# A change to a kernel

A Trainium2 kernel in raw Bass. Each change is traced through the code before it is run; then its result is given, and at the end why.

## The inputs

From the reference program:

~~~python
D_MODEL = 2048
BATCH = 1
SEQ = 256
DEPTH = 1
POOL_WIDTH = D_MODEL // 2
POOL_WINDOWS = (2, 4, 8, 16)
POOL_GROUP = POOL_WIDTH // len(POOL_WINDOWS)
LRU_WIDTH = D_MODEL // 2
LRU_HEADS = 8
LRU_HEAD_DIM = LRU_WIDTH // LRU_HEADS
CONV_WIDTH = 4
LRU_C = 8.0
MIX_WIDTH = POOL_WIDTH + LRU_WIDTH
IN_PROJ_WIDTH = POOL_WIDTH + 2 * LRU_WIDTH
PEER_HEADS = 8
PEER_N_KEYS = 128
PEER_N_EXPERTS = PEER_N_KEYS * PEER_N_KEYS
PEER_D_KEY = 256
PEER_HALF = PEER_D_KEY // 2
PEER_TOPK = 16
PEER_CHUNK = 128
EPS = 1e-6
CHUNK = 64
Q_BLOCK = 128
SB_HEADS = 8
SB_HEAD_DIM = 128
D_SB = SB_HEADS * SB_HEAD_DIM
D_CONV = D_MODEL // 2
CONV_WIDTH_2 = 31
D_FF = 4 * D_MODEL
IN_SPLITS = (D_SB, D_SB, D_SB, D_CONV, D_CONV, D_MODEL, D_MODEL)
D_IN = sum(IN_SPLITS)
_drawn_inputs = setup_inputs
def setup_inputs(seed=0):
    out = dict(first_inputs(seed))
    for name, value in second_inputs(seed + 1).items():
        if name != "x":
            out[name + "_2"] = value
    return out
def setup_inputs(seed=0):
    import zlib
    import numpy as np
    out = dict(_drawn_inputs(seed))
    spreads = {}
    factors = {'pool_b': 3.428,
     'gate_a_b': 22.026,
     'gate_x_b': 21.4,
     'g_pre_mix_2': 3.081,
     'g_conv_ln_2': 46.533,
     'b_conv_ln_2': 44.447,
     'g_post_mix_2': 10.321,
     'g_pre_mlp_2': 32.573,
     'g_post_mlp_2': 62.31,
     'b_in_2': 4.02,
     'b_dw_2': 5.443}
    for name, (base, spread) in spreads.items():
        noise = np.random.default_rng([zlib.crc32(name.encode()), seed]).standard_normal(out[name].shape)
        drawn = base * np.exp(spread * noise) if base else spread * noise
        out[name] = __import__('jax').numpy.asarray(drawn.astype(out[name].dtype))
    for name, factor in factors.items():
        out[name] = (out[name] * factor).astype(out[name].dtype)
    return out
~~~

## The kernel

This version passes the check below. Parts that the changes do not touch are left out, as marked.

~~~python
from contextlib import ExitStack
import concourse.bass as bass
from concourse import mybir
from concourse.alu_op_type import AluOpType as ALU
F32 = mybir.dt.float32
F32R = mybir.dt.float32r
BF16 = mybir.dt.bfloat16
U32 = mybir.dt.uint32
ACT = mybir.ActivationFunctionType
AX = mybir.AxisListType
T = 256
NRAW = 8
NW = 7
# ... lines 14 to 23 left out
CI, CTRI, CONE, CIOTA, CRC, CEND = 0, 128, 256, 384, 512, 576
N = 544
LX, PL, GT, OT, WQ = 0, 8, 16, 24, 40
KEPT = 8
UB = [56 + 16 * c for c in range(KEPT)] + [56 + 32 * c for c in range(KEPT, 8)]
VB = [56 + 16 * KEPT + 16 * c for c in range(KEPT)] + [b + 16 for b in UB[KEPT:]]
F0, SG, MG, YO = 312, 352, 384, 400
# ... lines 31 to 37 stand in the diff
def stage_of(u):
    if u < PL:
        return "lx", u, 0
    if u < GT:
        return "pl", u - PL, 0
    if u < OT:
        return "gt", u - GT, 0
    if u < WQ:
        return "ot", u - OT, 0
    if u < UB[0]:
# ... lines 48 to 63 left out
    c, j = divmod(u - M0, 32)
    return ("up", j, c) if j < 16 else ("dn", j - 16, c)
STAGE = [stage_of(u) for u in range(N)]
HALVES = []
for _u in range(N):
    if _u in GROUPS:
        HALVES += [(_u + _n, _p) for _p in range(2) for _n in range(GROUPS[_u])]
    elif _u not in INSIDE:
        HALVES += [(_u, 0), (_u, 1)]
NH = len(HALVES)
# ... lines 74 to 80 stand in the diff
for _u in range(N):
    _n[_u in SCALE_V] += STAGE[_u][0] in ("lx", "pl", "gt", "wq", "u", "gb", "ga", "qkv", "sg")
    SCALED.append(_n[_u in SCALE_V])
TSQ = []
_n = 0
for _u in range(N):
    TSQ.append(_n)
    _n += {"gt": 1, "ot": 1, "wq": 1, "u": 1, "gb": 1, "ga": 1, "qkv": 1, "sg": 1, "mg": 2, "up": 1}.get(STAGE[_u][0], 0)
    if _u == F0 - 1:
        NORM_TS = _n
        _n += 1
MIX = ((0, 1), (1, 2), (2, 4), (4, 6), (6, 8), (8, 10), (10, 12), (12, 14), (14, 16))
MIX_POOL = (4, 7)
MIX_DVE = [n for n in range(len(MIX)) if n not in MIX_POOL]
# ... lines 95 to 105 stand in the diff
ROUTE_AT = {61: ((0, 0),), 62: ((1, 0), (2, 0), (3, 0)), 63: ((0, 1), (1, 1)), 64: ((2, 1), (3, 1), (0, 2)),
            65: ((1, 2), (2, 2), (3, 2)), 66: ((0, 3),), 67: ((1, 3), (2, 3), (3, 3))}
INPUT_AT = {9: (0, 1, 2), 11: (3,)}
BETA_AT = {13: (0,), 15: (1,), 17: (2,), 18: (3,)}
SCAN_AT = {16: (0,), 17: (1,), 18: (2, 3), 19: (4, 5), 20: (6, 7)}
# ... lines 111 to 116 stand in the diff
    if _u >= WQ + 6 and _u % 2 == 0:
        CAND_AT[(_u - WQ - 6) // 2] = len(TOP_AT) + len(CAND_AT)
    if _u == WQ + 4:
# ... lines 120 to 122 left out
AT0 = [F0 + 10 * a + 11 for a in range(4)]
AT_PE, AT_ACT, AT_DVE, AT_POOL = (1, 7, 10), (2, 3, 9, 11), (2, 4, 8), (5, 8)
PAIRED = list(range(F0 + 1, F0 + 5)) + [a + t + 1 for a in AT0 for t in AT_PE] + [SG + 21, SG + 25]
PHASED += [F0 + 5] + [a + t + 2 for a in AT0 for t in (1, 7)] + [AT0[3] + 12, SG + 22, SG + 26]
# ... lines 127 to 134 left out
def build(nc, ins, out):
    ctx = ExitStack()
    with ctx:
# ... lines 138 to 141 left out
        def sem(name):
            return ctx.enter_context(nc.semaphore(name))
# ... lines 144 to 152 left out
        raw, lo = [wts[i][f"raw{i}"] for i in range(NRAW)], [wts[i][f"lo{i}"] for i in range(NRAW)]
        hi = [sb(f"hi{i}", [128, 8, 128], F32R) for i in range(NW)]
        ZA = sb("ZA", [128, 16, 512], F32R)
        X = sb("X", [128, 16, T])
# ... lines 157 to 196 left out
        acc, tQ = [sb(f"acc{i}", [128, T]) for i in range(2)], [sb(f"tQ{i}", [128, T]) for i in range(2)]
        tcol = sb("tcol", [128, 2])
        tA = [sb(f"tA{i}", [128, T]) for i in range(3)]
        tS = [sb(f"tS{i}", [128, T]) for i in range(4)]
        GB = [ps(f"G{i}") for i in range(4)]
        MB = [ps(f"M{i}") for i in range(4)]
        scr = nc.dram_tensor("g_scratch", [128 * 128 * T, 1], F32, kind="Internal").ap()
        hscr = nc.dram_tensor("h_scratch", [KEPT - 2, 128, 16 * T], F32, kind="Internal").ap()
        ident, tri, ones, iota = (con[:, c:c + 128] for c in (CI, CTRI, CONE, CIOTA))
        iota16 = con[:, CIOTA:CIOTA + 16]
        ZB, Y, S1, O, CV, A1, Gc = zb["ZB"], ry["Y"], zb["S1"], ry["O"], ry["CV"], rr["A1"], rr["Gc"]
# ... lines 208 to 218 left out
        def C(name, i=0):
            return col[:, COL0[name] + i:COL0[name] + i + 1]
        def over(r, n):
            return r[:, :].unsqueeze(1).broadcast_to([128, n, T])
        s_raw = [sem(f"s_raw{i}") for i in range(NRAW)]
        s_x = [sem(f"s_x{i}") for i in range(4)]
        s_g1, s_con, s_gw, s_poolw, s_keys, s_mn = (
            sem(n) for n in ("s_g1", "s_con", "s_gw", "s_poolw", "s_keys", "s_mn"))
        s_gz, s_ixa, s_idx = (sem(n) for n in ("s_gz", "s_ixa", "s_idx"))
        s_sc = [sem("s_sc0"), sem("s_sc1")]
        s_hs = [sem(f"s_hs{i}") for i in range(4)]
        s_hr = [sem("s_hr0"), sem("s_hr1")]
# ... lines 231 to 238 stand in the diff
        s_fo, s_pad, s_gpp, s_sqx, s_fs = (
            sem(n) for n in ("s_fo", "s_pad", "s_gpp", "s_sqx", "s_fs"))
        s_spa, s_spd, s_cv, s_gate, s_sg, s_dec, s_sq, s_b0, s_b1, s_scan, s_gel, s_gm = (
            sem(n) for n in ("s_spa", "s_spd", "s_cv", "s_gate", "s_sg", "s_dec", "s_sq", "s_b0", "s_b1", "s_scan", "s_gel", "s_gm"))
        s_tail, s_pmm, s_pd = sem("s_tail"), sem("s_pmm"), sem("s_pd")
        s_xa = sem("s_xa")
# ... lines 245 to 252 stand in the diff
            sem(n) for n in ("s_ucp", "s_sgl", "s_glu", "s_dw", "s_qkv", "s_vtm", "s_vt", "s_qk", "s_zt", "s_spx", "s_spm1", "s_spk", "s_trm", "s_tri", "s_msk", "s_ex", "s_avm", "s_av"))
        s_sig, s_lns, s_lnu, s_lnc, s_lnq, s_lnt, s_lnx, s_sgm, s_sil = (
            sem(n) for n in ("s_sig", "s_lns", "s_lnu", "s_lnc", "s_lnq", "s_lnt", "s_lnx", "s_sgm", "s_sil"))
        s_mg, s_u, s_yg, s_pmd, s_pmp, s_rsd, s_rsp, s_rsq, s_rss, s_rn = (
            sem(n) for n in ("s_mg", "s_u", "s_yg", "s_pmd", "s_pmp", "s_rsd", "s_rsp", "s_rsq", "s_rss", "s_rn"))
        s_rl, s_dy, s_yd, s_last, s_fm, s_fd, s_fp = (
            sem(n) for n in ("s_rl", "s_dy", "s_yd", "s_last", "s_fm", "s_fd", "s_fp"))
        def weights(u, p):
            st, i, c = STAGE[u]
            ks = range(8 * p, 8 * p + 8)
            if st == "lx":
                return ins["w_in"][8 + i, p], ZA, ks
            if st == "pl":
                return ins["w_in"][2 * POOL_G[i // 2] + i % 2, p], ZA, ks
            if st == "gt":
                return ins["w_in"][16 + i, p], ZA, ks
            if st == "ot":
                return ins["w_out"][i, p], ZB, ks if p else OUT_ORDER
            if st == "wq":
                return ins["wq"][i, p], ZA, ks
# ... lines 273 to 279 stand in the diff
                return ins["w_in2"][24 + i, p], ZA, ks
            if st == "qkv":
                return ins["w_in2"][8 * c + i, p], ZA, ks
            if st == "sg":
                return ins["w_in2"][40 + 16 * c + i, p], ZA, ks
            if st == "mg":
                return ins["w_sc"][i, p], ZB, ks
            if st == "yo":
                return ins["w_o"][i, p], ZA, ks
            if st == "up":
                return ins["w_up"][16 * c + i, p], ZA, ks
            return ins["w_down"][i, 2 * c + p], ZB, ks
        def scaled(u):
            return (s_scv if u in SCALE_V else s_scl), SCALED[u]
        def low_of(b):
            return b + 1 - sum(BANK[w] < b for w in NARROW)
        def mixed(n):
            a, b = MIX[n]
            if n in MIX_POOL:
                return U2[:, a:b, :]
            return MB[(1, 2, 0)[MIX_DVE.index(n) % 3]][:, 0:256 * (b - a)].rearrange("p (k t) -> p k t", k=b - a)
# ... lines 301 to 306 stand in the diff
        def sync_program(sp_):
            for h, (u, p) in enumerate(HALVES):
                if h == 3:
# ... lines 310 to 316 stand in the diff
                else:
                    sp_.wait_ge(s_fd, OUT_D.index(n) + 1)
                sp_.dma_start(out[:, 2 * n:2 * n + 2, :], X[:, 2 * n:2 * n + 2, :]).then_inc(s_out, 16)
            sp_.wait_ge(s_out, 128)
        def tensor_program(pe):
            def operand_ready(u, k):
                st, i, c = STAGE[u]
                if u == LX:
                    pe.wait_ge(s_zx, k + 1)
                elif u == OT and k < 8:
                    pe.wait_ge(s_zp, OUT_ORDER.index(k) + 1)
                elif u == OT:
# ... lines 329 to 338 stand in the diff
                    pe.wait_ge(s_zo, k + 1)
                elif u == MG:
                    pe.wait_ge(s_zc, k - 7)
                elif u == YO:
                    pe.wait_ge(s_zm, k + 1)
                elif u == M0:
                    pe.wait_ge(s_zr, MIX_OF[k] + 1)
                elif u in DNB:
                    pe.wait_ge(s_zf, 16 * c + k + 1)
            def weights_ready(h):
                pe.wait_ge(s_lo, h + 1)
# ... lines 350 to 355 stand in the diff
                if u in NARROW:
                    pe.matmul(G[:, 0:256], w, Z[:, k, 0:256], start=first, stop=False, skip_group_check=True)
                    pe.matmul(G[:, 0:256], w, Z[:, k, 256:512], start=False, stop=False, skip_group_check=True)
                else:
                    pe.matmul(G[:, 0:512], w, Z[:, k, :], start=first, stop=False, skip_group_check=True)
            def rest(u, p, n, k, G, last):
                m = pe.matmul(G[:, 0:256], lo[POS[u][p] % NRAW][:, k % 8, :], weights(u, p)[1][:, k, 0:256], start=False,
                              stop=last, skip_group_check=True)
                if n == 7:
                    m.then_inc(s_mm, 1)
# ... lines 366 to 372 left out
            def half(u, p):
# ... lines 374 to 378 left out
                ks = list(enumerate(weights(u, p)[2]))
                x = 0
                for step in rhythm(u, p):
                    for n, k in ks[x:x + step]:
                        operand_ready(u, k)
                        if n == 0:
                            pe.wait_ge(s_hi, POS[u][p] + 1)
                        high(u, p, k, GB[b % 4], n == 0 and start)
                    if x == 0:
                        weights_ready(POS[u][p])
# ... lines 389 to 400 stand in the diff
                                weights_ready(POS[w][p])
                            product(w, p, n, k, GB[BANK[w] % 4], p == 0 and n == 0, p == 1 and n == 7)
            def total(m, a, b=None, sem_a=None, sem_b=None):
                pe.wait_ge(*sem_a)
                t = pe.matmul(MB[m][:, 0:256], ones, a[:, :], start=True, stop=b is None, skip_group_check=True)
                if b is not None:
                    pe.wait_ge(*sem_b)
                    t = pe.matmul(MB[m][:, 0:256], ones, b[:, :], start=False, stop=True, skip_group_check=True)
                return t
            def gates(j):
                M = MB[(j + 1) % 4]
# ... lines 412 to 417 left out
                pe.matmul(M[:, 256:512], ry["gxw"][:, j, :], XC[:, j, :], start=True, stop=True,
                          skip_group_check=True).then_inc(s_gate, 1)
# ... lines 420 to 430 left out
            def scores(i):
                M, S = MB[(14 + i) % 4], tS[TSQ[WQ + i] % 4]
# ... lines 433 to 443 left out
            def attention(a, step):
                h0 = 2 * a
                if step == 0:
# ... lines 447 to 449 left out
                    for h in (h0, h0 + 1):
                        for b in range(2):
                            at = 256 * (h - h0) + 128 * b
                            t = pe.transpose(MB[0][:, at:at + 128], qkv[:, h % 4, 2, 128 * b:128 * b + 128], ident)
                    t.then_inc(s_vtm, 1)
                    for n in range(2):
# ... lines 456 to 461 left out
                        pe.matmul(M[:, 256:384], k[:, 128:256], q[:, 128:256], start=True, stop=True,
                                  skip_group_check=True).then_inc(s_qk, 1)
                if step == 1:
                    pe.wait_ge(s_spk, a + 1)
                    pe.wait_ge(s_vt, a + 1)
                    for n in range(2):
                        M, S = MB[(3, 0)[n]], sp[a % 2]
                        pe.matmul(M[:, 0:256], tri, S[:, n, 0:256], start=True, stop=False, skip_group_check=True)
                        pe.matmul(M[:, 128:256], ones, S[:, n, 256:384], start=False, stop=True, skip_group_check=True)
                        pe.matmul(M[:, 256:384], tri, S[:, n, 256:384], start=True, stop=True,
                                  skip_group_check=True).then_inc(s_trm, 1)
                if step == 2:
                    pe.wait_ge(s_ex, a + 1)
                    pe.wait_ge(s_zt, 2 * a + 1)
                    M, Z = MB[1], zs[a % 2]
                    for n in range(2):
                        v = VT[:, (h0 + n) % 4, :]
                        pe.matmul(M[:, 256 * n:256 * n + 256], v[:, 0:128], Z[:, n, 0:256], start=True, stop=False,
                                  skip_group_check=True)
# ... lines 481 to 483 left out
            def last_norm():
                pair = [GB[(BANK[N - 1] + n + 1) % 4][:, :] for n in range(len(OUT_E))]
                def add(n, src, first):
                    k = slice(2 * OUT_E[n], 2 * OUT_E[n] + 2)
                    return pe.matmul(pair[n], ident, src[:, k, :].rearrange("p k t -> p (k t)"), start=first, stop=not first,
                                     skip_group_check=True)
# ... lines 490 to 501 left out
                for M in (MB[2], GB[BANK[N - 1] % 4]):
                    pe.matmul(M[:, 0:256], ones, R2[:, :], start=True, stop=True, skip_group_check=True).then_inc(s_last, 1)
                add(2, X, True)
# ... lines 505 to 507 left out
            for u in range(N + 1):
                if u == M0:
                    total(0, acc[0], tQ[1], (s_acc, 59), (s_sqr, 64)).then_inc(s_mean, 1)
                if u == N:
                    last_norm()
# ... lines 513 to 521 stand in the diff
                for j in GATES_AT.get(u, ()):
                    gates(j)
                if u in (11, 13, 15, 17):
                    pool_dense((u - 11) // 2)
                if u == WQ + 1:
                    pe.wait_ge(s_pd, 8)
                    total(1, acc[0], None, (s_acc, 15)).then_inc(s_mean, 1)
# ... lines 529 to 532 left out
                if u == F0 + 2:
                    total(2, acc[0], None, (s_acc, 45)).then_inc(s_mean, 1)
# ... lines 535 to 587 left out
        def scalar_program(act):
# ... lines 589 to 600 left out
            def evac(u, part):
# ... lines 602 to 616 left out
                if st == "ot" and part == 1:
# ... lines 618 to 620 left out
                    act.activation((tQ[(i - 1) % 2] if i else acc[0])[:, :], X[:, i, :], ACT.Square).then_inc(s_sqr, 1)
                if st == "ot" and part == (1 if i == 15 else 3):
                    act.activation(ZA[:, i, 0:256], X[:, i, :], ACT.Copy, scale=C("g2", i)).then_inc(s_zhh, 1)
                if st == "u" and c < 2 and part == 3:
# ... lines 625 to 628 left out
                    act.wait_ge(*scaled(u))
                    act.activation((A1 if c else Y)[:, i, :], b[:, :], ACT.Gelu_apprx_tanh).then_inc(s_ag, 1)
                if st == "u" and 2 <= c < KEPT and part == 2:
                    act.wait_ge(*scaled(u))
                    act.activation(b[:, :], b[:, :], ACT.Gelu_apprx_tanh).then_inc(s_ag, 1)
# ... lines 634 to 661 stand in the diff
                    else:
                        act.wait_ge(s_glu, i - 1)
                    act.wait_ge(*scaled(u))
                    act.activation(acc[i % 2][:, :], b[:, :], ACT.Sigmoid, bias=C("b_in", 32 + i)).then_inc(s_sgl, 1)
                if st == "qkv" and part == 3:
                    if i >= 4:
                        act.wait_ge(s_qk, 2 * ((i - 4) // 2) + 2)
                    act.wait_ge(*scaled(u))
                    act.activation(qkv[:, i % 4, c, :], b[:, :], ACT.Identity, bias=C("b_in", 8 * c + i)).then_inc(s_qkv, 1)
                if st == "sg" and part == 3:
                    if c and i == 10:
                        act.wait_ge(s_dw, 8 * TAPS)
                    act.wait_ge(*scaled(u))
# ... lines 675 to 693 left out
                if u == M0 - 1 and part == 1:
                    G = GB[BANK[u] % 4][:, 0:256]
# ... lines 696 to 713 left out
                if st == "dn" and c == 3 and part == 2:
# ... lines 715 to 719 left out
                    if i == 15:
# ... lines 721 to 724 left out
                        for n, p in enumerate(OUT_E):
                            act.wait_ge(s_last, n + 3)
                            act.activation(X[:, 2 * p:2 * p + 2, :].rearrange("p k t -> p (k t)"),
                                           GB[(BANK[N - 1] + n + 1) % 4][:, :], ACT.Copy).then_inc(s_fo, 1)
                        for n, p in enumerate(OUT_E):
                            act.wait_ge(s_fo, n + 2)
                            act.dma_start(out[:, 2 * p:2 * p + 2, :], X[:, 2 * p:2 * p + 2, :]).then_inc(s_out, 16)
            def post_mix():
                for n, (a, b) in enumerate(MIX):
                    if n in MIX_POOL:
                        act.wait_ge(s_pmp, 2 * MIX_POOL.index(n) + 2)
                    else:
                        act.wait_ge(s_pmd, 2 * MIX_DVE.index(n) + 2)
# ... lines 738 to 749 stand in the diff
                if j == 0:
                    act.wait_ge(s_fs, 6)
                act.activation(rg[:, j, :], M[:, 0:256], ACT.Sigmoid, bias=C("gab", j)).then_inc(s_sg, 1)
                act.activation(ig[:, j, :], M[:, 256:512], ACT.Sigmoid, bias=C("gxb", j)).then_inc(s_sg, 1)
            def pool_split(n):
                for mi in range(2):
                    act.wait_ge(s_pd, 2 * n + mi + 1)
                    act.activation(ZB[:, 2 * POOL_G[n] + mi, 0:256], tQ[mi][:, :], ACT.Copy).then_inc(s_zph, 1)
            def decay(j0):
                for j in range(j0, j0 + 4):
                    act.wait_ge(s_sg, 2 * j + 2)
                    act.wait_ge(s_spd, 4)
                    act.activation(S1[:, j, :], rg[:, j, :], ACT.Tanh, scale=sp4[:, 2, j:j + 1]).then_inc(s_dec, 1)
# ... lines 763 to 767 left out
            def load_g(c):
                size = 16 * 128 * T
                src = scr[size * c:size * c + size, :].rearrange("(j i t) o -> i j (t o)", j=16, i=128)
                act.dma_start(Gc[:, :, :], src).then_inc(s_gc, 16)
# ... lines 772 to 799 left out
            for i in range(4):
                act.dma_start(X[:, xcut[i]:xcut[i + 1], :], ins["xT"][:, xcut[i]:xcut[i + 1], :]).then_inc(s_x[i], 16)
                if i == 0:
                    act.dma_start(col[:, 0:16], ins["cols"][:, 0:16]).then_inc(s_g1, 16)
            act.dma_start(col[:, 16:NCOL], ins["cols"][:, 16:NCOL]).then_inc(s_con, 16)
            act.dma_start(con[:, :], ins["con"][:, 0:CEND]).then_inc(s_con, 16)
            act.wait_ge(s_g1, 16)
            for k in range(16):
                if k in xcut:
                    act.wait_ge(s_x[xcut.index(k)], 16)
                act.activation(ZA[:, k, 0:256], X[:, k, :], ACT.Copy, scale=C("g1", k)).then_inc(s_zxh, 1)
                for h in SPLIT_X.get(k, ()):
                    prep(h)
            def squares(i):
                act.activation(sqx[:, 4 * i:4 * i + 4, :], X[:, 4 * i:4 * i + 4, :], ACT.Square).then_inc(s_sqx, 1)
# ... lines 815 to 827 stand in the diff
                    act.dma_start(neg[:, :], ins["con"][:, CEND + 384:CEND + 768]).then_inc(s_mn, 16)
                if WQ + 3 <= u < WQ + 19:
                    clear_g(u - WQ - 3)
# ... lines 831 to 833 left out
                if u == 2:
                    act.wait_ge(s_con, 32)
                    act.dma_start(ry["gaw"][:, :, :], ins["gaw"]).then_inc(s_gw, 16)
                    act.dma_start(ry["gxw"][:, :, :], ins["gxw"]).then_inc(s_gw, 16)
                if u == 3:
                    act.wait_ge(s_mean, 1)
                    act.activation(R1[:, :], MB[0][:, 0:256], ACT.Sqrt, scale=1.0 / 2048, bias=C("eps")).then_inc(s_root, 1)
# ... lines 841 to 868 left out
                if u in (60, 61, 63, 65):
# ... lines 870 to 874 left out
                    act.activation(fxs[n % 2][:, :, :, :], If[:, t, :, half, :].unsqueeze(3).broadcast_to([128, 8, 16, 16]),
                                   ACT.Copy).then_inc(s_ifx, 1)
# ... lines 877 to 880 left out
                if u == VB[0] - 8:
                    act.wait_ge(s_sc[0], 2048)
# ... lines 883 to 893 stand in the diff
                        load_h(c)
                if u == F0 + 2:
                    act.wait_ge(s_mean, 3)
                    act.activation(R3[:, :], MB[2][:, 0:256], ACT.Sqrt, scale=1.0 / 2048, bias=C("eps")).then_inc(s_root, 1)
                    act.wait_ge(s_nfd, 1)
                    b = tS[NORM_TS % 4]
                    act.activation(b[:, :], b[:, :], ACT.Sqrt, scale=1.0 / 2048, bias=C("eps")).then_inc(s_root, 1)
                for a, step in attention_at(u, AT_ACT):
                    attention(a, step)
                if u in (SG + 12, SG + 13):
                    for j in range(4 * (u - SG - 12), 4 * (u - SG - 12) + 4):
                        act.wait_ge(s_av, 4)
                        act.activation(ZB[:, j, 0:256], O[:, j, :], ACT.Copy).then_inc(s_zoh, 1)
# ... lines 907 to 931 left out
        def vector_program(dve):
# ... lines 933 to 937 left out
            def join(u, dst, n=0):
                b = BANK[u] + n
                dve.wait_ge(s_low, low_of(b))
                dve.tensor_tensor(dst, GB[b % 4][:, 0:256], tA[b % 3][:, :], ALU.add).then_inc(s_join, 1)
            def scale(u, b, R):
# ... lines 943 to 968 left out
            def evac(u, part):
# ... lines 970 to 1002 left out
                if u in SCALE_V and u >= WQ and part == (2 if u in (F0, F0 + 1) else 1):
                    if u == F0:
                        dve.wait_ge(s_rc, 1)
                    scale(u, b[:, :], R2)
                if st == "gt" and part == 3:
                    dve.wait_ge(s_zgh, i + 1)
                    dve.tensor_tensor(ZB[:, 8 + i, 256:512], b[:, :], ZB[:, 8 + i, 0:256].bitcast(F32),
                                      ALU.subtract).then_inc(s_zg, 1)
                if st == "ot" and part == (1 if i == 15 else 3):
# ... lines 1012 to 1028 stand in the diff
                    if i == 0:
                        dve.wait_ge(s_ucp, 5)
                    dve.scalar_tensor_tensor(out=UC[i % 5][:, 30:286], in0=b[:, :], scalar=C("b_in", 24 + i),
                                             in1=acc[i % 2][:, :], op0=ALU.add, op1=ALU.mult).then_inc(s_glu, 1)
                if st == "mg" and part == 1:
                    ring_free(q + 1)
                    join(u, tS[(q + 1) % 4][:, :], 1)
                if st == "mg" and part == 3:
                    dve.wait_ge(s_zmh, i + 1)
                    dve.tensor_tensor(ZA[:, i, 256:512], b[:, :], ZA[:, i, 0:256].bitcast(F32),
                                      ALU.subtract).then_inc(s_zm, 1)
# ... lines 1040 to 1092 left out
            def pool_tail(n, u):
# ... lines 1094 to 1100 left out
                src, w, at = b, 1, TAIL_END[n - 1] if n else 0
# ... lines 1102 to 1115 left out
            def pool_dense(n):
                M = MB[(n + 1) % 4]
# ... lines 1118 to 1127 left out
            def top16(srcs, vals, idxs, width, sem_, at, last):
                R = [mr[t][:, 0:width] for t in range(2)]
# ... lines 1130 to 1143 left out
            def route(i):
                h, s = divmod(i, 2)
                M = MB[(14 + i) % 4]
# ... lines 1147 to 1181 left out
            def match(n):
                t, half = divmod(n, 2)
                at = selb[:, half, t, :].rearrange("p (h k) -> p h k", h=8).unsqueeze(2).broadcast_to([128, 8, 16, 16])
# ... lines 1185 to 1223 left out
            def softmax(t, step):
                s3 = TS[:, t, :].rearrange("p (h k) -> p h k", h=8)
                g3 = sel[:, t, :].rearrange("p (h k) -> p h k", h=8)
                if step == 0:
                    dve.tensor_tensor(g3, s3, s3[:, :, 0:1].broadcast_to([128, 8, 16]), ALU.subtract).then_inc(s_sfs, 1)
                else:
                    dve.wait_ge(s_sfe, t + 1)
                    dve.tensor_reduce(sm[:, t, 0:8], g3, AX.X, ALU.add).then_inc(s_sfn, 1)
                    dve.wait_ge(s_sfn, 3 * t + 1)
                    dve.reciprocal(sm[:, t, 0:8], sm[:, t, 0:8]).then_inc(s_sfn, 1)
# ... lines 1234 to 1242 stand in the diff
            def depthwise(first, count):
                for x in range(first, min(first + count, 8 * TAPS)):
                    j, k = divmod(x, TAPS)
                    b, w = UC[j % 5], C("w_dw", 8 * k + j)
                    if k == 0:
                        dve.wait_ge(s_glu, j + 1)
                        dve.tensor_scalar(CV[:, j, :], b[:, 0:256], w, C("b_dw", j), ALU.mult, ALU.add).then_inc(s_dw, 1)
# ... lines 1250 to 1269 left out
            for k in range(16):
                dve.wait_ge(s_zxh, k + 1)
                dve.scalar_tensor_tensor(out=ZA[:, k, 256:512], in0=X[:, k, :], scalar=C("g1", k),
                                         in1=ZA[:, k, 0:256].bitcast(F32), op0=ALU.mult, op1=ALU.subtract).then_inc(s_zx, 1)
                for h in SPLIT_X.get(k, ()):
                    prep(h)
            def squares_sum(p):
                dve.wait_ge(s_sqx, 2 * p + 2)
                for n, w in enumerate((4, 2, 1)):
                    a, b = sqx[:, 8 * p:8 * p + w, :], sqx[:, 8 * p + w:8 * p + 2 * w, :]
                    if n:
                        dve.wait_ge(s_fs, 3 * p + n)
                    dve.tensor_tensor(a if w > 1 else tQ[p][:, :].unsqueeze(1), a, b, ALU.add).then_inc(s_fs, 1)
            taps = 0
# ... lines 1284 to 1296 stand in the diff
                    dve.wait_ge(s_con, 32)
                    dve.tensor_tensor(gpp[:, :], col[:, COL0["gpost"]:COL0["gpost"] + 16],
                                      col[:, COL0["gpmlp"]:COL0["gpmlp"] + 16], ALU.mult).then_inc(s_gpp, 1)
# ... lines 1300 to 1443 left out
        def pool_program(pool):
            def scale(u, b, R):
                pool.wait_ge(s_join, BANK[u] + 1)
                pool.tensor_tensor(b, b, R[:, :], ALU.mult).then_inc(s_scl, 1)
            def evac(u, part):
# ... lines 1449 to 1451 left out
                if st == "ot" and part == 1:
                    pool.wait_ge(s_join, BANK[u] + 1)
                    pool.tensor_tensor(X[:, i, :], b[:, :], X[:, i, :], ALU.add).then_inc(s_xa, 1)
                    if i:
                        pool.wait_ge(s_sqr, i + 1)
                        if i > 1:
                            pool.wait_ge(s_acc, i - 1)
                        pool.tensor_tensor(acc[0][:, :], acc[0][:, :], tQ[(i - 1) % 2][:, :], ALU.add).then_inc(s_acc, 1)
                if st in ("wq", "u") and u not in SCALE_V and part == 1:
# ... lines 1461 to 1481 stand in the diff
                    pool.tensor_tensor(b[:, :], b[:, :], SGS[:, i, :], ALU.mult).then_inc(s_mg, 1)
                if st == "mg" and part == 2:
                    t = tS[(q + 1) % 4]
                    pool.wait_ge(s_join, BANK[u] + 2)
# ... lines 1486 to 1489 left out
                if st == "yo" and part == 1 and 0 < i < 15:
                    pool.wait_ge(s_sqr, i + 49)
                    if i >= 2:
                        pool.wait_ge(s_acc, i + 44)
                    pool.tensor_tensor(acc[0][:, :], acc[0][:, :], tQ[(i - 1) % 2][:, :], ALU.add).then_inc(s_acc, 1)
# ... lines 1495 to 1513 left out
            def gate_kept(c, n):
# ... lines 1515 to 1521 left out
                pool.tensor_tensor(B[:, k, :], B[:, k, :], Gc[:, k, :], ALU.mult).then_inc(s_gta, 1)
# ... lines 1523 to 1530 left out
                    pool.indirect_dma_start(scr, bass.IndirectOffsetOnAxis(IDX[:, t, k:k + 1], 0), sel[:, t, k:k + 1], None,
                                            compute_op=ALU.add).then_inc(s_sc[t], 16)
            for b in XL:
# ... lines 1534 to 1541 stand in the diff
                        pool.memset(b[:, 0:30], 0.0).then_inc(s_ucp, 1)
                if WQ + 5 <= u < WQ + 21 and u % 2 == 1:
                    h = (u - WQ - 5) // 2
# ... lines 1545 to 1622 left out
def _gemm(w):
    K, N = w.shape
# ... lines 1625 to 1635 left out
    before = (i[:, None] < i[None, :]).astype(f)
# ... lines 1637 to 1684 left out
~~~

## The check

Each version is built for the chip and then run in the instruction-level simulator with its race detector on. The run must end, and the outputs must be finite and agree with the reference within bounds. A version can fail by a data race, a semaphore race, a deadlock, NaN or inf, wrong values, a read of memory that it has not written, or a refusal by the build. The simulator fills memory that was never written with NaN and refuses most reads of bytes that still belong to an earlier tile.

## Change 1, to the kernel above

~~~diff
--- before.py
+++ after.py
@@ -31,7 +31,7 @@
 M0 = 416
 UPB = [M0 + 32 * c for c in range(4)]
 DNB = [M0 + 16 + 32 * c for c in range(4)]
-GROUPS = {LX: 3, VB[0]: 2, M0: 3}
+GROUPS = {LX: 3, F0: 2, M0: 3}
 INSIDE = [g + n for g, c in GROUPS.items() for n in range(1, c)]
 OUT_ORDER = (6, 7, 4, 5, 2, 3, 0, 1)
 POOL_G = (3, 2, 1, 0)
@@ -74,7 +74,7 @@
 POS = [[0, 0] for _ in range(N)]
 for _h, (_u, _p) in enumerate(HALVES):
     POS[_u][_p] = _h
-BANK = [u + max(0, min(u, YO) - MG) for u in range(N + 1)]
+BANK = [u + max(0, min(u, YO) - MG) - max(0, min(u, F0) - VB[0]) for u in range(N + 1)]
 SCALE_V = list(range(OT)) + list(range(UB[0], VB[0])) + list(range(F0, MG))
 SCALED = []
 _n = [0, 0]
@@ -95,11 +95,11 @@
 MIX_OF = [n for n, (a, b) in enumerate(MIX) for _ in range(a, b)]
 def evacuated_at(u):
     held = {0: 4, 1: 4, 2: 4, 3: 5, WQ: WQ + 2, F0: F0 + 3, F0 + 1: F0 + 3, M0: M0 + 3, M0 + 1: M0 + 3, M0 + 2: M0 + 4}
-    return [w for w in range(max(0, u - 3), min(u, N)) if held.get(w, w + 1) == u]
+    return [w for w in range(max(0, u - 3), min(u, N)) if held.get(w, w + 1) == u and STAGE[w][0] != "v"]
 def split_ahead(u):
     return [h for h in ((6,) if u == 0 else (2 * u + 5, 2 * u + 6)) if h < NH]
 NARROW = (M0 - 1, N - 1)
-PHASED = [19, OT + 1, VB[0] + 2] + UB[KEPT:] + [v + 1 for v in VB[1:]] + [MG, YO + 1, M0 + 3, M0 + 5, M0 + 17, M0 + 19] + [
+PHASED = [19, OT + 1, MG, YO + 1, M0 + 3, M0 + 5, M0 + 17, M0 + 19] + [
     u for c in range(1, 4) for u in (UPB[c], DNB[c] + 1)]
 OUT_E, OUT_D, OUT_P = (0, 1, 2), (3, 4, 5), (6, 7)
 OUT_PAIRS = (6, 3, 4, 5, 7)
@@ -111,6 +111,15 @@
 GATES_AT = {5: (0, 1), 6: (2,), 7: (3, 4), 8: (5, 6), 9: (7,)}
 SPLIT_X = {0: (0, 1), 1: (2,), 7: (3, 4, 5)}
 TAIL_END = [7, 13, 18, 22]
+V_LAST = VB[KEPT - 1]
+SUMS_AT = {V_LAST + 4 * q + 5 + n: t for q in range(3) for n, t in enumerate(((4 * q, 4 * q + 1), (4 * q + 2,), (4 * q + 3,)))}
+def gates_split_at(u):
+    if u < VB[0]:
+        return (0, range(4)) if u == VB[0] - 1 else None
+    if u == VB[0]:
+        return 0, range(4, 8)
+    c, n = divmod(u - VB[0] + 3, 16)
+    return (c, (2 * n, 2 * n + 1)) if n < 4 and 0 < c < KEPT else None
 ROUNDS = [(t, h) for h in range(8) for t in range(2)]
 TOP_AT, CAND_AT = {}, {}
 for _u in range(WQ + 4, WQ + 22):
@@ -231,8 +240,8 @@
         s_gc, s_out = sem("s_gc"), sem("s_out")
         s_hi, s_lo, s_mm, s_low, s_join, s_scl, s_scv = (
             sem(n) for n in ("s_hi", "s_lo", "s_mm", "s_low", "s_join", "s_scl", "s_scv"))
-        s_zxh, s_zx, s_zph, s_zp, s_zgh, s_zg, s_zhh, s_zh, s_zah, s_za, s_zuh, s_zu = (
-            sem(n) for n in ("s_zxh", "s_zx", "s_zph", "s_zp", "s_zgh", "s_zg", "s_zhh", "s_zh", "s_zah", "s_za", "s_zuh", "s_zu"))
+        s_zxh, s_zx, s_zph, s_zp, s_zgh, s_zg, s_zhh, s_zh, s_zah, s_za = (
+            sem(n) for n in ("s_zxh", "s_zx", "s_zph", "s_zp", "s_zgh", "s_zg", "s_zhh", "s_zh", "s_zah", "s_za"))
         s_zih, s_zi, s_zoh, s_zo, s_zch, s_zc, s_zmh, s_zm, s_zrh, s_zr, s_zfh, s_zf = (
             sem(n) for n in ("s_zih", "s_zi", "s_zoh", "s_zo", "s_zch", "s_zc", "s_zmh", "s_zm", "s_zrh", "s_zr", "s_zfh", "s_zf"))
         s_mean, s_root, s_rcp, s_sqr, s_acc = (sem(n) for n in ("s_mean", "s_root", "s_rcp", "s_sqr", "s_acc"))
@@ -245,8 +254,8 @@
         s_key, s_top, s_route, s_cand, s_ctop, s_if, s_dga, s_eq, s_ifx, s_pkd, s_sel = (
             sem(n) for n in ("s_key", "s_top", "s_route", "s_cand", "s_ctop", "s_if", "s_dga", "s_eq", "s_ifx", "s_pkd", "s_sel"))
         s_sfs, s_sfe, s_sfn = sem("s_sfs"), sem("s_sfe"), sem("s_sfn")
-        s_ag, s_gta, s_gl2, s_gm2, s_vx = (
-            sem(n) for n in ("s_ag", "s_gta", "s_gl2", "s_gm2", "s_vx"))
+        s_ag, s_gta, s_vea, s_ved, s_vtp, s_vad = (
+            sem(n) for n in ("s_ag", "s_gta", "s_vea", "s_ved", "s_vtp", "s_vad"))
         s_xg, s_nfp, s_nfd, s_rc, s_xs = (
             sem(n) for n in ("s_xg", "s_nfp", "s_nfd", "s_rc", "s_xs"))
         s_ucp, s_sgl, s_glu, s_dw, s_qkv, s_vtm, s_vt, s_qk, s_zt, s_spx, s_spm1, s_spk, s_trm, s_tri, s_msk, s_ex, s_avm, s_av = (
@@ -273,7 +282,9 @@
             if st == "u":
                 return ins["pu"][16 * c + i, p], ZA, ks
             if st == "v":
-                return ins["pv"][i, 2 * c + p], ZB, ks
+                q, n = i // 4, 2 * (i % 4) + p
+                part = ins["pv"][4 * q:4 * q + 4, 2 * c + n // 4, :, 256 * (n % 4):256 * (n % 4) + 256]
+                return part.rearrange("q p f -> p q f"), ZB, range(2 * n, 2 * n + 2)
             if st == "gb":
                 return ins["w_in2"][32 + i, p], ZA, ks
             if st == "ga":
@@ -301,6 +312,11 @@
         def done(u, p=1):
             return POS[u][p] + 1
         xcut = (0, 1, 5, 10, 16)
+        VM = [(MB[0], MB[1]), (GB[0], GB[1]), (GB[2], GB[3]), (MB[2], MB[3])]
+        def by_token(q, h):
+            return A1[:, 4 * q + 2 * h:4 * q + 2 * h + 2, :].rearrange("p k t -> p (k t)")
+        def by_feature(i):
+            return VM[i // 4][i % 4 // 2][:, 256 * (i % 2):256 * (i % 2) + 256]
         def spilled(u):
             n = u - UB[2]
             return s_hs[n % 4], 16 * (n // 4 + 1)
@@ -310,7 +326,10 @@
                     sp_.wait_ge(s_x[2], 16)
                 if h >= NRAW:
                     sp_.wait_ge(s_mm, h - NRAW + 1)
-                sp_.dma_start(raw[h % NRAW][:, :], weights(u, p)[0]).then_inc(s_raw[h % NRAW], 16)
+                r = raw[h % NRAW][:, :]
+                if STAGE[u][0] == "v":
+                    r = r.rearrange("p (q f) -> p q f", q=4)
+                sp_.dma_start(r, weights(u, p)[0]).then_inc(s_raw[h % NRAW], 16)
             for n in OUT_PAIRS:
                 if n in OUT_P:
                     sp_.wait_ge(s_fp, 2 * OUT_P.index(n) + 2)
@@ -329,10 +348,6 @@
                     pe.wait_ge(s_zg, k - 7)
                 elif u == WQ:
                     pe.wait_ge(s_zh, k + 1)
-                elif u in VB[:KEPT] and k % 2 == 0:
-                    pe.wait_ge(s_za, 8 * c + k // 2 + 1)
-                elif u in VB[KEPT:]:
-                    pe.wait_ge(s_zu, 16 * (c - KEPT) + k + 1)
                 elif u == F0:
                     pe.wait_ge(s_zi, k + 1)
                 elif u == MG and k < 8:
@@ -350,6 +365,8 @@
             def bank_free(b):
                 if b >= 4:
                     pe.wait_ge(s_join, b - 3)
+                if BANK[F0] <= b < BANK[F0] + 4:
+                    pe.wait_ge(s_vad, 8 if b % 4 < 2 else 12)
             def high(u, p, k, G, first):
                 w = hi[POS[u][p] % NW][:, k % 8, :]
                 Z = weights(u, p)[1]
@@ -389,12 +406,40 @@
                     for n, k in ks[x:x + step]:
                         rest(u, p, n, k, GB[b % 4], n == 7 and stop)
                     x += step
+            def expert_half(u, p):
+                i, c = STAGE[u][1:]
+                q, n = i // 4, 2 * (i % 4) + p
+                if c == 0 and n == 0:
+                    pe.wait_ge(s_join, BANK[VB[0]])
+                if q == 0:
+                    pe.wait_ge(s_za, 8 * c + n + 1)
+                weights_ready(POS[u][p])
+                whi = hi[POS[u][p] % NW][:, :, :].rearrange("p (q k) f -> p q k f", k=2)
+                wlo = lo[POS[u][p] % NRAW][:, :, :].rearrange("p (q k) f -> p q k f", k=2)
+                for x in range(2):
+                    for h, G in enumerate(VM[q]):
+                        zhi, zlo = (ZB[:, 2 * n + x, at:at + 128] for at in (128 * h, 256 + 128 * h))
+                        pe.matmul(G[:, :], zhi, whi[:, :, x, :], start=c == 0 and n == 0 and x == 0, stop=False, skip_group_check=True)
+                        pe.matmul(G[:, :], zhi, wlo[:, :, x, :], start=False, stop=False, skip_group_check=True)
+                        m = pe.matmul(G[:, :], zlo, whi[:, :, x, :], start=False, stop=c == 7 and n == 7 and x == 1,
+                                      skip_group_check=True)
+                m.then_inc(s_mm, 1)
+            def expert_turn(q):
+                pe.wait_ge(s_vea, q + 1)
+                pe.wait_ge(s_ved, q + 1)
+                for i in range(4 * q, 4 * q + 4):
+                    for h in range(2):
+                        at = 128 * (i % 4)
+                        t = pe.transpose(by_feature(i)[:, 128 * h:128 * h + 128], by_token(q, h)[:, at:at + 128], ident)
+                    t.then_inc(s_vtp, 1)
             def group(u):
                 units = range(u, u + GROUPS[u])
                 for w in units:
                     bank_free(BANK[w])
                 for p in range(2):
                     for n, k in enumerate(range(8 * p, 8 * p + 8)):
+                        if u == F0 and k == 4:
+                            expert_turn(3)
                         operand_ready(u, k)
                         for w in units:
                             if n == 0:
@@ -513,9 +558,14 @@
                     break
                 if u in GROUPS:
                     group(u)
+                elif STAGE[u][0] == "v":
+                    expert_half(u, 0)
+                    expert_half(u, 1)
                 elif u not in INSIDE:
                     half(u, 0)
                     half(u, 1)
+                if u in range(V_LAST + 4, F0, 4):
+                    expert_turn((u - V_LAST) // 4 - 1)
                 if u == 3:
                     pe.wait_ge(s_con, 32)
                     total(0, tQ[0], tQ[1], (s_fs, 3), (s_fs, 6)).then_inc(s_mean, 1)
@@ -634,28 +684,6 @@
                 if st == "u" and 2 <= c < KEPT and part == 3:
                     act.wait_ge(s_ag, 16 * c + i + 1)
                     act.dma_start(hscr[c - 2][:, T * i:T * i + T], b[:, :]).then_inc(spilled(u)[0], 16)
-                if st == "u" and c >= KEPT and part == 2:
-                    act.wait_ge(*scaled(u))
-                    act.activation(b[:, :], b[:, :], ACT.Gelu_apprx_tanh).then_inc(s_gl2, 1)
-                if st == "u" and c >= KEPT and part == 3:
-                    act.wait_ge(s_gm2, 16 * (c - KEPT) + i + 1)
-                    act.wait_ge(s_mm, done(VB[c - 1] + 15, i // 8))
-                    act.activation(ZB[:, i, 0:256], b[:, :], ACT.Copy).then_inc(s_zuh, 1)
-                if st == "v" and c == 7 and part == 2:
-                    act.wait_ge(s_join, BANK[u] + 1)
-                    if i >= 2:
-                        act.wait_ge(s_acc, 2 * i + 12)
-                    act.activation((tQ[0] if i else acc[0])[:, :], X[:, i, :], ACT.Square).then_inc(s_sqr, 1)
-                    act.activation(X[:, i, :], X[:, i, :], ACT.Copy, scale=C("gf", i)).then_inc(s_xg, 1)
-                    if i == 15:
-                        act.wait_ge(s_xg, i + 1)
-                        act.activation(ZA[:, i, 0:256], X[:, i, :], ACT.Copy, scale=C("gpm", i)).then_inc(s_zih, 1)
-                    if i >= 2:
-                        act.wait_ge(s_acc, 2 * i + 13)
-                    act.wait_ge(s_xg, i + 1)
-                    act.activation((tQ[1] if i else acc[1])[:, :], X[:, i, :], ACT.Square).then_inc(s_sqr, 1)
-                if st == "v" and c == 7 and i < 15 and part == 3:
-                    act.activation(ZA[:, i, 0:256], X[:, i, :], ACT.Copy, scale=C("gpm", i)).then_inc(s_zih, 1)
                 if st == "gb" and part == 3:
                     if i < 2:
                         act.wait_ge(s_mean, 4)
@@ -738,12 +766,27 @@
                     act.activation(ZA[:, a:b, 0:256], mixed(n), ACT.Copy).then_inc(s_zrh, 1)
                     if n == 6:
                         prep(2 * M0 + 6)
-            def gate_split(c, part):
-                for n in range(4 * part, 4 * part + 4):
+            def gate_split(c, pairs):
+                for n in pairs:
                     if c:
-                        act.wait_ge(s_mm, done(VB[c] - 1, part))
+                        act.wait_ge(s_mm, done(VB[c] - 4 + n // 2, n % 2))
                     act.wait_ge(s_gta, 4 * c + n // 2 + 1)
                     act.activation(ZB[:, 2 * n:2 * n + 2, 0:256], HB[c % 2][:, 2 * n:2 * n + 2, :], ACT.Copy).then_inc(s_zah, 1)
+            def expert_out(q):
+                act.wait_ge(s_mm, done(V_LAST + 4 * q + 3))
+                act.wait_ge(s_za, 64)
+                act.activation(by_token(q, 0), VM[q][0][:, :], ACT.Copy).then_inc(s_vea, 1)
+            def expert_sum(i):
+                act.wait_ge(s_vad, i + 1)
+                if i >= 2:
+                    act.wait_ge(s_acc, 2 * i + 12)
+                act.activation((tQ[0] if i else acc[0])[:, :], X[:, i, :], ACT.Square).then_inc(s_sqr, 1)
+                act.activation(X[:, i, :], X[:, i, :], ACT.Copy, scale=C("gf", i)).then_inc(s_xg, 1)
+                act.wait_ge(s_xg, i + 1)
+                act.activation(ZA[:, i, 0:256], X[:, i, :], ACT.Copy, scale=C("gpm", i)).then_inc(s_zih, 1)
+                if i >= 2:
+                    act.wait_ge(s_acc, 2 * i + 13)
+                act.activation((tQ[1] if i else acc[1])[:, :], X[:, i, :], ACT.Square).then_inc(s_sqr, 1)
             def gates(j):
                 M = MB[(j + 1) % 4]
                 act.wait_ge(s_gate, j + 1)
@@ -815,13 +858,15 @@
             squares(0)
             squares(1)
             for u in range(N + 1):
-                if u in VB[1:KEPT]:
-                    gate_split(VB.index(u), 0)
-                if u in VB[:KEPT]:
-                    gate_split(VB.index(u), 1)
+                if u == F0:
+                    expert_out(3)
                 walk(u, evac, prep)
-                if u == VB[0] - 1:
-                    gate_split(0, 0)
+                if gates_split_at(u):
+                    gate_split(*gates_split_at(u))
+                if u in range(V_LAST + 4, F0, 4):
+                    expert_out((u - V_LAST) // 4 - 1)
+                for i in SUMS_AT.get(u, range(12, 16) if u == F0 else ()):
+                    expert_sum(i)
                 if u == F0:
                     act.wait_ge(s_mm, done(F0 - 1))
                     act.dma_start(mask[:, :], ins["con"][:, CEND:CEND + 384]).then_inc(s_mn, 16)
@@ -883,11 +928,8 @@
                     act.wait_ge(s_sc[1], 2048)
                     load_g(0)
                 for c in range(7):
-                    if c < KEPT and u == VB[c]:
+                    if u == VB[c]:
                         act.wait_ge(s_gta, 4 * c + 4)
-                        load_g(c + 1)
-                    if c >= KEPT and u == VB[c] + 1:
-                        act.wait_ge(s_gm2, 16 * (c - KEPT + 1))
                         load_g(c + 1)
                 for c in range(2, KEPT):
                     if u == VB[c - 2] + 1:
@@ -1012,17 +1054,6 @@
                     dve.wait_ge(s_zhh, i + 1)
                     dve.scalar_tensor_tensor(out=ZA[:, i, 256:512], in0=X[:, i, :], scalar=C("g2", i),
                                              in1=ZA[:, i, 0:256].bitcast(F32), op0=ALU.mult, op1=ALU.subtract).then_inc(s_zh, 1)
-                if st == "u" and c >= KEPT and part == 3:
-                    dve.wait_ge(s_zuh, 16 * (c - KEPT) + i + 1)
-                    dve.tensor_tensor(ZB[:, i, 256:512], b[:, :], ZB[:, i, 0:256].bitcast(F32),
-                                      ALU.subtract).then_inc(s_zu, 1)
-                if st == "v" and part == 1:
-                    dve.wait_ge(s_vx, 16 * c + i + 1)
-                    join(u, X[:, i, :])
-                if st == "v" and c == 7 and part == (1 if i == 15 else 3):
-                    dve.wait_ge(s_zih, i + 1)
-                    dve.scalar_tensor_tensor(out=ZA[:, i, 256:512], in0=X[:, i, :], scalar=C("gpm", i),
-                                             in1=ZA[:, i, 0:256].bitcast(F32), op0=ALU.mult, op1=ALU.subtract).then_inc(s_zi, 1)
                 if st == "ga" and part == 2:
                     dve.wait_ge(*scaled(u))
                     dve.wait_ge(s_sgl, i + 1)
@@ -1234,9 +1265,19 @@
                     dve.wait_ge(s_sfn, 3 * t + 2)
                     dve.tensor_tensor(g3, g3, sm[:, t, 0:8].unsqueeze(2).broadcast_to([128, 8, 16]),
                                       ALU.mult).then_inc(s_sfn, 1)
-            def gate_split(c, part):
+            def expert_out(q):
+                dve.wait_ge(s_mm, done(V_LAST + 4 * q + 3))
+                dve.tensor_copy(by_token(q, 1), VM[q][1][:, :]).then_inc(s_ved, 1)
+            def expert_add(i):
+                dve.wait_ge(s_vtp, i + 1)
+                dve.tensor_tensor(X[:, i, :], X[:, i, :], by_feature(i), ALU.add).then_inc(s_vad, 1)
+            def expert_low(i):
+                dve.wait_ge(s_zih, i + 1)
+                dve.scalar_tensor_tensor(out=ZA[:, i, 256:512], in0=X[:, i, :], scalar=C("gpm", i),
+                                         in1=ZA[:, i, 0:256].bitcast(F32), op0=ALU.mult, op1=ALU.subtract).then_inc(s_zi, 1)
+            def gate_split(c, pairs):
                 B = HB[c % 2]
-                for n in range(4 * part, 4 * part + 4):
+                for n in pairs:
                     dve.wait_ge(s_zah, 8 * c + n + 1)
                     dve.tensor_tensor(ZB[:, 2 * n:2 * n + 2, 256:512], B[:, 2 * n:2 * n + 2, :],
                                       ZB[:, 2 * n:2 * n + 2, 0:256].bitcast(F32), ALU.subtract).then_inc(s_za, 1)
@@ -1284,13 +1325,17 @@
             for u in range(N + 1):
                 if u == SG + 19:
                     depthwise(taps, 1000)
-                if u in VB[1:KEPT]:
-                    gate_split(VB.index(u), 0)
-                if u in VB[:KEPT]:
-                    gate_split(VB.index(u), 1)
+                if u == F0:
+                    expert_out(3)
                 walk(u, evac, prep)
-                if u == VB[0] - 1:
-                    gate_split(0, 0)
+                if gates_split_at(u):
+                    gate_split(*gates_split_at(u))
+                if u in range(V_LAST + 4, F0, 4):
+                    expert_out((u - V_LAST) // 4 - 1)
+                for i in SUMS_AT.get(u, range(12, 16) if u == F0 else ()):
+                    expert_add(i)
+                for i in SUMS_AT.get(u, range(12, 16) if u == F0 else ()):
+                    expert_low(i)
                 if u in (0, 1):
                     squares_sum(u)
                 if u == 2:
@@ -1461,21 +1506,6 @@
                     if u == WQ:
                         pool.wait_ge(s_rcp, 2)
                     scale(u, b[:, :], R2)
-                if st == "u" and c >= KEPT and part == 2:
-                    pool.wait_ge(s_gl2, 16 * (c - KEPT) + i + 1)
-                    if i == 0:
-                        pool.wait_ge(s_gc, 16 * c + 16)
-                    pool.tensor_tensor(b[:, :], b[:, :], Gc[:, i, :], ALU.mult).then_inc(s_gm2, 1)
-                if st == "v" and part == 1:
-                    t = tA[BANK[u] % 3]
-                    pool.wait_ge(s_low, low_of(BANK[u]))
-                    pool.tensor_tensor(t[:, :], t[:, :], X[:, i, :], ALU.add).then_inc(s_vx, 1)
-                if st == "v" and c == 7 and part == 2 and i:
-                    for n in range(2):
-                        pool.wait_ge(s_sqr, 2 * i + n + 17)
-                        if i >= 2:
-                            pool.wait_ge(s_acc, 2 * i - 3 + n + 15)
-                        pool.tensor_tensor(acc[n][:, :], acc[n][:, :], tQ[n][:, :], ALU.add).then_inc(s_acc, 1)
                 if st == "mg" and part == 1:
                     pool.wait_ge(s_join, BANK[u] + 1)
                     pool.wait_ge(s_sig, 2 * i + 1)
@@ -1534,8 +1564,17 @@
                 pool.memset(b[:, 0:3], 0.0).then_inc(s_pad, 1)
             for b in UP:
                 pool.memset(b[:, :, 0:16], 0.0).then_inc(s_pad, 1)
+            def expert_squares(i):
+                for n in range(2):
+                    pool.wait_ge(s_sqr, 2 * i + n + 17)
+                    if i >= 2:
+                        pool.wait_ge(s_acc, 2 * i - 3 + n + 15)
+                    pool.tensor_tensor(acc[n][:, :], acc[n][:, :], tQ[n][:, :], ALU.add).then_inc(s_acc, 1)
             for u in range(N + 1):
                 walk(u, evac, lambda h: None)
+                for i in SUMS_AT.get(u, range(12, 16) if u == F0 else ()):
+                    if i:
+                        expert_squares(i)
                 if u == F0:
                     pool.wait_ge(s_gta, 4 * KEPT)
                     for b in UC:
~~~

### Trace

**Step 1. The diff by hunk.**
- GROUPS: the pair moves from VB[0]=184 to F0=312. INSIDE and HALVES follow.
- BANK: the v units 184..311 use no bank numbers.
- evacuated_at drops "v"; PHASED is shortened.
- SUMS_AT and gates_split_at are new.
- Semaphores s_zuh, s_zu, s_gl2, s_gm2, s_vx go; s_vea, s_ved, s_vtp, s_vad come.
- weights("v"): a slice of pv over four output blocks, two k each. The sync DMA views raw as q=4.
- VM, by_token (in A1) and by_feature (in the VM banks) are new.
- PE: expert_half, expert_turn, a bank_free clause and the F0 group hook.
- ACT: gate_split by pairs, expert_out, expert_sum, load_g condition.
- DVE: expert_out, expert_add, expert_low. Pool: expert_squares.
- Removed: the per-unit v join, square and split code, and the c >= KEPT branches.

**Step 2. Bank numbering.** BANK[183]=183, BANK[184]=184, BANK[312]=312-128=184, BANK[313]=185. Joins through unit 183 make s_join 184. `pe.wait_ge(s_join, BANK[VB[0]])` needs 184, and evacuated_at(184) gives 183. At F0, bank_free(184) needs s_join 181 and s_vad 8. Bank 184%4=0 is GB[0], part of VM[1], whose features are 4..7, so 8 adds release it. Banks 186 and 187 are VM[2], released by 12. The numbers agree.

**Step 3. Are the weights the same elements?** The old `pv[i, 2c+p]` held k = 8p..8p+7 in 128-column blocks. For n=5: block 2c+1, columns 256..511, hence kk=2,3, hence k=10,11. The range is `range(2n, 2n+2)` = 10, 11. raw becomes (q, k2, f128), and `"p (q k) f -> p q k f"` with k=2 recovers it. Moving is [128,4,128] = 512 columns, one full bank; stationary is 128 token columns. Output is tokens by features, and the three products zhi·whi, zhi·wlo, zlo·whi match the old ones. The lo dtype is left out, but the old code also paired lo with Z hi.

**Step 4. Does start clear a live partial sum?** `start=c==0 and n==0 and x==0` occurs once per G. The four q pairs are eight distinct banks, so no group clears another. For MB banks, the first product follows s_za 1, hence a gated Gc, hence load_g(0) after the scatters at VB[0]-8. The routing readers of MB precede those. Their exact lines are left out.

**Step 5. ZB reuse.** Chunk 1: u=197 gives divmod(16,16)=(1,0), pairs 0,1; u=200 gives pairs 6,7. The wait is done(VB[1]-4+n//2, n%2): for n=0 half (196,0), for n=7 half (199,1). The last reader of k=2n,2n+1 is q=3, unit 196+n//2, half n%2. That is exact. Chunk 7 ends at u=296. PE waits s_za 8c+n+1 at q=0. Weights for 200 are prepared by u=198, so neither side blocks the other.

**Step 6. A1 as by_token.** Chunk 7 is in HB[1]. Is it still being read at expert_out(0), u=300? ACT has `wait_ge(s_za, 64)`. DVE waits s_mm done(299), and PE passed s_za 64 before that. It is ordered.

**Step 7. Counts.** expert_sum(0) and (1) run at u=301, 2 at 302, 3 at 303; 12..15 at F0. For i=2, ACT needs s_acc 16; the earlier 15 plus Pool's i=1 give 16 and 17. Pool i=15 waits s_sqr 47 and 48, and ACT reaches 16+32=48. The total is s_acc 15+30=45, which `total(2, ...)` needs.

**Step 8. Order at the turns.** Turn 0 follows unit 300 and needs s_vea 1 and s_ved 1, set after done(299). Turns 1 and 2 follow 304 and 308. Turn 3 sits at k=4 of group F0. It needs expert_out(3), which comes first in ACT's and DVE's F0 trips and depends only on done(311). Operands 0..3 need s_zi 4, supplied by expert_low 0..3. There is no cycle.

**Step 9. PSUM during a turn.** The write is `pe.transpose(by_feature(i)[:, 128 * h:...], ...)`, then `t.then_inc(s_vtp, 1)` for each i. The read is `dve.wait_ge(s_vtp, i + 1)` and a tensor_tensor on by_feature(i). by_feature(0) is MB[0] columns 0..255, and by_feature(1) is MB[0] columns 256..511: `VM[i // 4][i % 4 // 2]` gives both one bank. After s_vtp=1, DVE may read MB[0] while PE writes the two transposes of i=1 into MB[0], on all quadrants. Is there a wait between them? PE's loop has none, and DVE asks only for i+1=1.

The Trainium skill's PSUM page says a TensorE write and a VectorE read of one bank and quadrant collide even at disjoint columns, and that the guard has to go by bank.

Does timing separate them? Preparing at u=301 reaches h=607, whose hi slot needs s_mm 601, half (300,0). DVE can therefore be waiting at s_vtp 1 when PE turns. The i=1 transposes follow at once. The same holds for i=2, 4, 6, 8, 10, 12, 14.

**Step 10. Does the printed code respect banks elsewhere?** join waits s_low before reading the other half of GB. gates increments s_gate once, after both halves. The V transposes give one s_vtm after all four. last_norm writes its total into two banks. The per-i s_vtp is the exception.

**Step 11. Accesses in expert_out.** ACT reads VM[q][0] and DVE VM[q][1], different banks, after s_mm of the last half; PE turns only after both. This one is clean. Each DVE add takes one PSUM and one SBUF input, which is legal.

**Step 12. Weighing.** Arithmetic, layout, counts and progress hold on the printed lines. What remains is the even-feature add beside the odd-feature transposes in one bank, ordered by nothing, first at turn 0. The bytes are disjoint, so a purely byte-wise detector would stay silent and the version would pass. The forecast is a reported PSUM bank conflict.

Verdict before the run: it fails with a data race (chance of passing: 36 in 100).

### Result

The version failed with a data race.

~~~text
PsumBankConflict: PSUM bank conflict (core 0): DVE READ(M0) and the earlier PE WRITE(M0) both use PSUM bank 4, partitions 0-31, and nothing orders them: the earlier instruction is PE instruction #8767 and engine DVE is only synchronized with PE instructions through #8765.
Prior Instruction I-25999 :  PE Matmult out=[dt.float32@M0_set+384:[[512, 128], [1, 128]]] in=[dt.float32@con_set:[[576, 128], [1, 128]], dt.float32@A1_set+640:[[4096, 128], [1, 128]]] start_tensor_calc=True stop_tensor_calc=True is_transpose=True tile_size=(128, 128) tile_position=(0, 0)  update:S[s_vtp]++1
Current Instruction I-11549 : DVE TensorTensor wait:S[s_vtp]>=1 out=[dt.float32@X_set:[[4096, 128], [1, 256]]] in=[dt.float32@X_set:[[4096, 128], [1, 256]], dt.float32@M0_set:[[512, 128], [1, 256]]] op=AluOpType.add  update:S[s_vad]++1
~~~

## Trying a fix

Step 9 found this fault. PE #8767, writing M0+384, is the last transpose of feature 1. The DVE add of feature 0 waits s_vtp 1, set by #8765. A repair must make both adds wait for their bank's last transpose; the DVE wait suffices, and PE needs no change.

~~~diff
--- before.py
+++ after.py
@@ -1270,5 +1270,5 @@
                 dve.tensor_copy(by_token(q, 1), VM[q][1][:, :]).then_inc(s_ved, 1)
             def expert_add(i):
-                dve.wait_ge(s_vtp, i + 1)
+                dve.wait_ge(s_vtp, i - i % 2 + 2)
                 dve.tensor_tensor(X[:, i, :], X[:, i, :], by_feature(i), ALU.add).then_inc(s_vad, 1)
             def expert_low(i):
~~~

The adds of features 0 and 1 now both wait s_vtp 2, those of 14 and 15 wait 16, so every transpose into a bank precedes its reads. expert_turn raises four counts with no wait on s_vad inside, so no cycle arises. The remaining risk is a fault that the stop at turn 0 hid: turn 3 inside group F0, or A1 reused by a left-out alias. The printed waits give no sign of one. Chance of passing: 82 in 100.

The patched version passed the check.

The run confirms that the new wait closes the bank conflict and that nothing behind turn 0 fails the check; it was not run on a chip. It cures the fault with one wait. That both adds must wait for the bank's last transpose, as written before the run, is one way, not the only one: for features 0, 4, 8, 12 and 14 PE could instead wait for the even add's `s_vad` before it writes the odd feature's transposes. The wait on DVE gives up only the overlap of an even feature's add with the odd feature's transposes, which the one bank forbids. The odd adds' waits keep their values, and the printed code shows no other place to mend.

## Why change 1 failed

The deciding rule is that a PE write and a DVE read of one PSUM bank and quadrant have to be ordered, even on disjoint columns. It comes from the Trainium skill's PSUM page, and the check enforces it. Before the change, `join` waited for `s_low` before it read a GB bank, and no expert output was turned in PSUM.

By that page a chip is harmed when the two overlap: `PSUM_COLLISION`, status 1004, and mostly wrong data for the reader.

The trace in hindsight. The forecast was right. Step 9 decided it, with the right bank, pair and missing wait. It has a short count and a claim that is too wide. The count: "reaches h=607, whose hi slot needs s_mm 601, half (300,0)". `split_ahead(301)` gives 607 and 608, and 608 needs `s_mm` 602, half (300,1). That is still before turn 0, so the finding stands; the wait itself is in left-out lines. The claim is "The same holds for i=2, 4, 6, 8, 10, 12, 14", which is false for 2, 6 and 10. `SUMS_AT` puts the add of feature 2 at u=302, after the `walk` that prepares h=610. The raw load of 610 waits for `s_mm` 603, half (301,0), which PE issues after the whole of turn 0. Features 6 and 10 are ordered in the same way after turns 1 and 2. This takes the left-out `walk` to prepare the halves that `split_ahead` lists. The exposed even features are 0, 4, 8, 12 and 14. Step 12's doubt about a byte-wise detector is settled: the check tracks banks. Steps 3 and 4 rested partly on left-out lines (the lo dtype, the routing readers of MB). The patched version keeps the layout, ZB reuse, turn order and counts of steps 2 to 8, and changes only the value of `s_vtp` that the even adds wait for, so its pass supports those steps in the simulator.

To carry over. When a change makes PE fill a PSUM bank in pieces and signals each piece to another engine, check which bank the next piece is written to: where both touch the same quadrant, each write and each read must be ordered, even where the columns are disjoint. Either the signal that the reader waits for comes after PE's last write there, or PE waits for the reader before it writes the next piece.
